# A change to a kernel

A Trainium2 kernel in raw Bass. Each change is traced through the code before it is run; then its result is given, and at the end why.

## The inputs

From the reference program:

~~~python
D_MODEL = 1024
BATCH = 1
SEQ = 512
DEPTH = 2
HEAD_DIM = 64
MOBA_HEADS = 8
SB_HEADS = 8
MOBA_WIDTH = MOBA_HEADS * HEAD_DIM
SB_WIDTH = SB_HEADS * HEAD_DIM
ATTN_IN = 3 * (MOBA_WIDTH + SB_WIDTH)
ATTN_OUT = MOBA_WIDTH + SB_WIDTH
MOBA_BLOCK = 256
MOBA_TOPK = 3
MOBA_Q_CHUNK = 32
SB_Q_BLOCK = 128
ROPE_THETA = 500000.0
ROPE_DIMS = HEAD_DIM // 4
GDN_HEADS = 8
GDN_HEAD_DIM = 128
GDN_WIDTH = GDN_HEADS * GDN_HEAD_DIM
GDN_IN = 4 * GDN_WIDTH + 2 * GDN_HEADS
GDN_CONV = 4
GDN_CHUNK = 64
FFN_HIDDEN = -(-8 * D_MODEL // (3 * 256)) * 256
N_EVEN = (DEPTH + 1) // 2
N_ODD = DEPTH // 2
EPS = 1e-6
GRID_W = 64
CTX_LEN = 256
N_GROUPS = 4
GROUP_W = D_MODEL // N_GROUPS
A_HEADS = GROUP_W // HEAD_DIM
A_KV_HEADS = A_HEADS // 2
A_WINDOW = 128
BLK = 128
CONV_CH = GROUP_W
CONV_K = 31
C_HEADS = GROUP_W // HEAD_DIM
C_QK_DIM = HEAD_DIM // 2
C_V_DIM = HEAD_DIM
D_HEADS = GROUP_W // HEAD_DIM
NA_KH = 8
NA_KW = 16
FFN_HIDDEN_2 = -(-8 * D_MODEL // (3 * 256)) * 256
def setup_inputs(seed=0):
    out = dict(first_inputs(seed))
    for name, value in second_inputs(seed + 1).items():
        if name != "x":
            out[name + "_2"] = value
    return out
def setup_inputs(seed=0):
    import zlib
    import numpy as np
    out = dict(_drawn_inputs(seed))
    spreads = {}
    factors = {'norm_mix_g': 2.925,
     'gdn_norm_g': 5.172,
     'attn_sink_2': 8.0,
     'conv_b_2': 8.0,
     'conv_ln_g_2': 3.568,
     'conv_ln_b_2': 21.39,
     'diff_lq1_2': 8.0,
     'diff_lk1_2': 8.0,
     'diff_lq2_2': 8.0,
     'diff_lk2_2': 8.0,
     'diff_subln_g_2': 4.237,
     'na_rpb_2': 44.154,
     'norm_ffn_g': 3.169}
    for name, (base, spread) in spreads.items():
        noise = np.random.default_rng([zlib.crc32(name.encode()), seed]).standard_normal(out[name].shape)
        drawn = base * np.exp(spread * noise) if base else spread * noise
        out[name] = jnp.asarray(drawn.astype(out[name].dtype))
    for name, factor in factors.items():
        out[name] = (out[name] * factor).astype(out[name].dtype)
    return out
~~~

## The kernel

This version passes the check below. Parts that the changes do not touch are left out, as marked.

~~~python
from contextlib import ExitStack
import numpy as np
import concourse.bass as bass
from concourse import mybir
F32 = mybir.dt.float32
F32R = mybir.dt.float32r
I32 = mybir.dt.int32
ALU = mybir.AluOpType
ACT = mybir.ActivationFunctionType
AX_X = mybir.AxisListType.X
P = 128
D = 1024
DC = D // P
T = 512
TC = 256
TA = T + TC
NT = T // P
F = 2816
FC = F // P
# ... lines 20 to 23 left out
SLOTS = 4
TILE = DC * 256
UP = FC // 2
# ... lines 27 to 55 left out
    for layer in range(4):
# ... lines 57 to 74 left out
def build_program(nc, w_tiles, d_tiles, xT, ctxT, positions, consts, params, rope_tables, bias_tables, outT):
    COUNT = {step[0]: step[2] for step in linear_plan()}
    G0, E0, at, read = {}, {}, 0, 8
# ... lines 78 to 80 left out
        G0[name], FROM[name] = at, FROM[again] if again else seen[kind]
# ... lines 82 to 86 left out
    with ctx:
        def sb(name, shape, dt=F32):
            return ctx.enter_context(nc.sbuf_tensor(name, shape, dt))
        def sem(name):
            return ctx.enter_context(nc.semaphore(name))
        with ExitStack() as rounded:
            RING_R = rounded.enter_context(nc.sbuf_tensor("RING_R", [P, SLOTS, TILE], F32R))
        ring = sb("ring", [P, SLOTS, TILE])
        X = sb("X", [P, DC, TA])
# ... lines 96 to 104 left out
        with ExitStack() as mixer:
            def part(name, shape, dt=F32):
                return mixer.enter_context(nc.sbuf_tensor(name, shape, dt))
# ... lines 108 to 114 left out
        with ExitStack() as ffn:
            def part(name, shape, dt=F32R):
                return ffn.enter_context(nc.sbuf_tensor(name, shape, dt))
            with ExitStack() as heads:
                O_HI = heads.enter_context(nc.sbuf_tensor("O_HI", [P, DC, TA], F32R))
                O_LO = heads.enter_context(nc.sbuf_tensor("O_LO", [P, DC, TA], F32R))
            with ExitStack() as hidden:
                HID_HI = hidden.enter_context(nc.sbuf_tensor("HID_HI", [P, UP, T], F32R))
                HID_LO = hidden.enter_context(nc.sbuf_tensor("HID_LO", [P, UP, T], F32R))
            with ExitStack() as side_in:
                side_in.enter_context(nc.sbuf_tensor("CTX_GAP", [P, 11 * TA], F32R))
                CTX_HI = side_in.enter_context(nc.sbuf_tensor("CTX_HI", [P, DC, TC], F32R))
                CTX_LO = side_in.enter_context(nc.sbuf_tensor("CTX_LO", [P, DC, TC], F32R))
            NORMED = part("NORMED", [P, DC, T], F32)
# ... lines 129 to 134 stand in the diff
            NORM_SUM = part("NORM_SUM", [P, TA], F32)
            NORM_SQ = part("NORM_SQ", [P, 2, TA], F32)
            part("GAP", [P, 3200 - 4 * TA])
            with ExitStack() as units:
                units.enter_context(nc.sbuf_tensor("UNIT_GAP", [P, 2 * TILE], F32R))
                U_HI = units.enter_context(nc.sbuf_tensor("U_HI", [P, 2, TILE // 2], F32R))
                U_LO = units.enter_context(nc.sbuf_tensor("U_LO", [P, 2, TILE // 2], F32R))
            W_HI, W_LO = part("W_HI", [P, 2, TILE]), part("W_LO", [P, 2, TILE])
            H_HI, H_LO = part("H_HI", [P, DC, T]), part("H_LO", [P, DC, T])
# ... lines 144 to 153 left out
        x_loaded = sem("x_loaded")
        ctx_loaded = sem("ctx_loaded")
        tile_loaded = [sem(f"tile_loaded{s}") for s in range(SLOTS)]
        tile_done = sem("tile_done")
# ... lines 158 to 166 left out
        def sig(name):
            if name not in scratch:
                scratch[name] = sem(name)
            return scratch[name]
# ... lines 171 to 177 left out
        def over_tiles(eng, n, body, chain=None):
# ... lines 179 to 194 left out
        def over_pairs(eng, n, first, second, chain=None, steps=0):
            base = chain.n if chain else 0
            with eng.Fori(0, n // 2) as i:
                if chain:
                    chain.n = i * (2 * steps) + base
                for v in range(2):
                    first(i * 2 + v, v, i)
                    second(i * 2 + v, v, i)
            if chain:
                chain.n = base + steps * n
# ... lines 205 to 223 left out
        def wait_tile(pe, name, u, i):
            g = G0[name] + u
            pe.wait_ge(tile_loaded[g % SLOTS], (i + g // SLOTS + 1) * 16)
            return g % SLOTS
        def pe_feature_tiles(pe, name, src, segs, n, first=0, chunks=2, nb=None, ready=None):
# ... lines 229 to 231 left out
            def body(t, u, i):
# ... lines 233 to 243 left out
                mm.then_inc(tile_done, 1)
            over_tiles(pe, n, body)
        def act_copy_tiles(act, name, dst, segs, n, first=0, chunks=2, nb=None, scale=1.0):
            g0 = G0[name] + first
# ... lines 248 to 250 left out
            def body(t, u, i):
                act.wait_ge(tile_done, t + (g0 + 1))
# ... lines 253 to 269 left out
        def act_token_tiles(act, name, dst, tokens, n, first, cols=256, nb=4, col0=0):
            g0 = G0[name] + first
# ... lines 272 to 280 left out
        SPLIT, _n = {}, 0
# ... lines 282 to 293 left out
        def side(name):
            return COUNT[name] > OWN[name]
        def parts_of(name):
            return DOWN if name.startswith("down") else TILE
        def round_tile(act, name, u, i, m, used=None):
# ... lines 299 to 307 left out
        def rest_tile(eng, name, u, i, m, used=None):
            g = G0[name] + u
            apart = 2 if side(name) else 1
            b = (SPLIT[name] + (u // apart if not isinstance(m, int) else m)) % 2
            eng.wait_ge(sig("tile_rounded"), m + (SPLIT[name] + PIECES))
            w = parts_of(name)
            eng.tensor_tensor(W_LO[:, b, 0:w], ring[:, g % SLOTS, 0:w], W_HI[:, b, 0:w].bitcast(F32),
                              ALU.subtract).then_inc(sig("tile_split"), 1)
        def opens(name):
            return name in NEXT.values() and name.startswith("up") and name.endswith("00")
        def over_own(eng, name, body, between=None, chain=None, steps=0, apart_first=False):
            pairs = side(name)
            n = OWN[name]
            per = 2 if pairs else SLOTS
            apart = SLOTS // per
            first = 1 if apart_first else 0
            def step(m, v, i):
                if pairs and between:
                    between(m, v * apart + 1, i)
                body(m, v * apart, i)
            for m in range(first):
                step(m, m, 0)
            rounds = (n - 1 - first) // per
            base = chain.n if chain else 0
            if rounds:
                with eng.Fori(0, rounds) as i:
                    if chain:
                        chain.n = i * (per * steps) + base
                    for v in range(first, first + per):
                        step(i * per + v, v, i)
            if chain:
                chain.n = base + per * steps * rounds
            for m in range(first + rounds * per, n):
                step(m, m, 0)
        def next_own(eng, name, split, m, u, i):
            if split is rest_tile and takes_rest(name) == "gpsimd" and eng is not nc.gpsimd:
                return
            n = OWN[name]
            if not isinstance(m, int) or m < n - 1:
                split(eng, name, u + (2 if side(name) else 1), i, m + 1)
            elif name in NEXT:
                split(eng, NEXT[name], 0, 0, 0, G0[name] + (2 if side(name) else 1) * (n - 2) + 1)
        def pe_three(pe, o, w, hi, lo, x_hi, x_lo, n, wait=None):
# ... lines 351 to 357 left out
        def pe_three_pair(pe, o, w, cols, hi, lo, x_hi, x_lo, n, wait=None, issued=None):
            for k in range(n):
                if wait:
                    wait(k)
                for j in range(2):
                    to = PS[:, o + j * 512:o + j * 512 + w]
                    mm = pe.matmul(to, hi[:, cols(k, j)], x_hi(k), start=k == 0, stop=False)
                    if issued:
                        issued(k, j, mm)
                    pe.matmul(to, hi[:, cols(k, j)], x_lo(k), start=False, stop=False)
                    mm = pe.matmul(to, lo[:, cols(k, j)], x_hi(k), start=False, stop=k == n - 1)
            return mm
        def tile_cols(k, j):
# ... lines 371 to 376 left out
        def pe_out(pe, name, segs):
# ... lines 378 to 384 left out
            for m in range(OWN[name]):
# ... lines 386 to 388 left out
                if m == 0:
                    (c0, w), later = segs[0], segs[1:]
                    for p0 in range(0, DC, side_by_side):
# ... lines 392 to 396 left out
                        for p in range(p0, p0 + side_by_side):
                            if p // 2 < PIECES - 1:
                                pe.wait_ge(sig("piece_split"), b_p + p // 2 + 1)
                            else:
                                pe.wait_ge(sig("tile_split"), SPLIT[name] + 1)
                            pe.wait_ge(sig("heads_split"), b + p + 1)
                            for j in range(2):
# ... lines 404 to 407 left out
                                if p == DC - 1 and not later:
                                    mm.then_inc(tile_done if j else sig("out_first_done"), 1)
                    if not later:
                        continue
                else:
                    pe.wait_ge(sig("tile_split"), SPLIT[name] + m + 1)
                for j in range(2):
# ... lines 415 to 417 left out
                    mm.then_inc(tile_done if j else sig("out_first_done"), 1)
# ... lines 419 to 422 left out
        def act_out(act, name, segs, chain):
# ... lines 424 to 428 left out
            for x in range(PIECES):
                round_piece(act, name, x, heads_order(name)[2 * x] // 2)
                for k in heads_order(name)[2 * x:2 * x + 2]:
# ... lines 432 to 435 left out
                    act.activation(O_HI[:, k, 0:width], H[:, k, 0:width], ACT.Copy).then_inc(sig("heads_rounded"), 1)
# ... lines 437 to 454 left out
        def round_piece(act, name, n, x):
            g, b = G0[name], SPLIT[name] % 2
            if n == 0:
                act.wait_ge(tile_loaded[g % SLOTS], (g // SLOTS + 1) * 16)
                act.wait_ge(tile_done, g)
            c = slice(x * TILE // PIECES, (x + 1) * TILE // PIECES)
            act.activation(W_HI[:, b, c], ring[:, g % SLOTS, c], ACT.Copy).then_inc(
                sig("tile_rounded") if n == PIECES - 1 else sig("piece_rounded"), 1)
        def rest_piece(pool, name, n, x):
            g, b = G0[name], SPLIT[name] % 2
            if n == PIECES - 1:
                pool.wait_ge(sig("tile_rounded"), SPLIT[name] + PIECES)
# ... lines 467 to 469 left out
            pool.tensor_tensor(W_LO[:, b, c], ring[:, g % SLOTS, c], W_HI[:, b, c].bitcast(F32), ALU.subtract).then_inc(
                sig("tile_split") if n == PIECES - 1 else sig("piece_split"), 1)
# ... lines 472 to 481 left out
        def dve_out(dve, name, gate, segs):
# ... lines 483 to 486 left out
            for p, k in enumerate(heads_order(name)):
# ... lines 488 to 490 left out
                dve.tensor_tensor(O_LO[:, k, 0:width], H[:, k, 0:width], O_HI[:, k, 0:width].bitcast(F32),
                                  ALU.subtract).then_inc(sig("heads_split"), 1)
            b = base("dve", "out_first_done", OWN[name])
            for m in range(OWN[name]):
                for j in range(2):
                    if j or len(segs) == 2:
                        dve.wait_ge(tile_done, G0[name] + m + 1)
# ... lines 498 to 504 left out
        def pe_up(pe, layer, name, w):
            e0 = E0[name]
            normed = wait_normed(pe) if name[-1] == "0" else None
            def product(m, u, i, beside=None):
                v = u // (2 if side(name) else 1)
                b = (SPLIT[name] + v) % 2
                pe.wait_ge(sig("tile_split"), m + (SPLIT[name] + 1))
                pe.wait_ge(evac_done, m + (e0 - 1))
                per = products_per_tile(layer + 1, half)
# ... lines 514 to 525 stand in the diff
                              ahead_of, issued).then_inc(tile_done, 2 if side(name) and isinstance(m, int) and m == UP - 1 else 1)
            half = int(name[-1])
            if side(name):
                if half == 0:
                    pe_rows(pe, layer + 1, name)
                product(0, 0, 0)
                with pe.Fori(0, (UP - 3) // 2) as i:
# ... lines 533 to 538 left out
        def act_up(act, name, w):
            g0, e0 = G0[name], E0[name]
            apart = 2 if side(name) else 1
            def body(m, u, i):
# ... lines 543 to 545 left out
                act.wait_ge(tile_done, i * SLOTS + (g0 + u + 1))
# ... lines 547 to 549 left out
                act.activation(HID_HI[:, bass.ds(m, 1), 0:w], HIDDEN[:, v:v + 1, 0:w], ACT.Copy).then_inc(sig("hidden_rounded"), 1)
            over_own(act, name, body, apart_first=opens(name))
        def dve_up(dve, layer, name, w, chain):
            apart = 2 if side(name) else 1
            b = base("dve", "gate_silu", UP)
# ... lines 555 to 561 stand in the diff
                dve.wait_ge(sig("hidden_rounded"), m + (b2 + 1))
# ... lines 563 to 573 stand in the diff
            def wait_hidden(k):
                if k in (0, UP - 1):
                    pe.wait_ge(sig("hidden_split"), b_h + (UP if k else UP - 1))
            def product(m, u, i):
                b, o = (SPLIT[name] + u) % 2, 1024 + (u % 2) * 512
                pe.wait_ge(sig("tile_split"), m + (SPLIT[name] + 1))
                pe.wait_ge(evac_done, m + (e0 - 1))
                col = lambda k: slice(k * P, (k + 1) * P)
                pe_three(pe, o, w, lambda k: W_HI[:, b, col(k)], lambda k: W_LO[:, b, col(k)],
# ... lines 583 to 602 left out
        def closing_columns(layer, name):
            return (T, TC) if name[-2] == "1" else (0, TA if layer == 1 else T)
# ... lines 605 to 611 stand in the diff
                over_own(pool, name, body, apart_first=opens(name))
        def act_round(act, name):
            over_own(act, name, lambda m, u, i: next_own(act, name, round_tile, m, u, i))
        def act_beside(act, layer, name, k):
            if name == "down201":
                act_split_chunk(act, NORMED_CTX, TC, MOD[:, layer % 2, 3 * DC:4 * DC, 1], k)
            elif name == "down211":
                act_split_chunk(act, NORMED_4, T, MOD[:, (layer + 1) % 2, 0:DC, 0], k, bufs=4)
        def dve_beside(dve, layer, name, k):
            if name == "down201":
                if k == 0:
                    dve.wait_ge(sig("norm_rstd"), RSTD_NO["up200"])
# ... lines 624 to 637 left out
        def act_down(act, layer, name, chain):
# ... lines 639 to 647 left out
            for m in range(DC + 1):
                if m < DC:
                    next_own(act, name, round_tile, m, m, 0)
                elif name == "down211":
                    first_in_halves(act, LAST)
                elif both:
                    round_in(act, 2, 0, done)
                if m:
                    act.wait_ge(evac_done, E0[name] + m)
                    if both:
                        act_both_square(act, m - 1)
# ... lines 659 to 665 stand in the diff
                return
            act_rstd(act, closing_bank(name), c0, width, chain)
            act_beside(act, layer, name, DC - 1)
        def pool_down(pool, layer, name):
# ... lines 670 to 673 left out
            for m in range(DC):
                if takes_rest(name) == "gpsimd":
                    next_own(pool, name, rest_tile, m, m, 0)
                if m >= 2:
                    pool_add(pool, m - 1, width)
        def dve_down(dve, layer, name, gate, c0, w, chain):
            g0 = G0[name]
            after = "after_" + name
            def body(m, u, i):
                next_own(dve, name, rest_tile, m, u, i)
                if after in G0 and isinstance(m, int) and m == DC - 2:
# ... lines 685 to 690 stand in the diff
                                         scalar=gate[:, bass.ds(m, 1)], in1=X[:, bass.ds(m, 1), c0:c0 + w],
                                         op0=ALU.mult, op1=ALU.add).then_inc(evac_done, 1)
            if not closes(name):
                over_own(dve, name, body)
                return
            for m in range(DC):
                if name == "down101" and m >= 2:
                    dve_both_add(dve, m - 1)
                body(m, m, 0)
# ... lines 700 to 705 stand in the diff
        def act_square(act, k, c0, w):
            b = base("act", "norm_added", DC - 2) if k == 0 else BASE["act", "norm_added"] - (DC - 2)
# ... lines 708 to 711 left out
            act.activation(to, X[:, k, c0:c0 + w], ACT.Square).then_inc(sig("norm_squared"), 1)
# ... lines 713 to 747 left out
        def act_both_square(act, k):
# ... lines 749 to 751 left out
            act.activation(to, X[:, k, 0:T], ACT.Square, scale=BOTH_SCALE[:, k:k + 1]).then_inc(sig("both_squared"), 1)
# ... lines 753 to 783 left out
        def act_split_chunk(act, normed, w, shift, k, hi=H_HI, bufs=DC):
            act.wait_ge(sig("split_norm_scaled"), base("act", "split_norm_scaled", 1) + 1)
            act.activation(hi[:, k, 0:w], normed[:, k % bufs, 0:w], ACT.Identity, bias=shift[:, k:k + 1]).then_inc(
                sig("split_norm_rounded"), 1)
        def round_second(act, name, n):
            apart = 2 if side(name) else 1
            g, b = G0[name] + apart, (SPLIT[name] + 1) % 2
            if n == 0:
                act.wait_ge(tile_loaded[g % SLOTS], (g // SLOTS + 1) * 16)
                act.wait_ge(tile_done, G0[name])
            c = slice(n * TILE // 4, (n + 1) * TILE // 4)
# ... lines 795 to 804 stand in the diff
            dve_scaled_chunk(dve, NORMED, 0, T, gain, 0, rstd=rstd)
            dve_scaled_chunk(dve, NORMED, 0, T, gain, 1, rstd=rstd)
            for k in range(DC):
                if name == "attn_in" and k in FIRST_PIECES:
                    rest_first_piece(dve, FIRST_PIECES.index(k))
# ... lines 810 to 815 stand in the diff
        def round_first_piece(act, n):
            g, c = G0["attn_in"], piece_cols(n)
            if n == 0:
                act.wait_ge(tile_loaded[g % SLOTS], (g // SLOTS + 1) * 16)
            act.activation(W_HI[:, 0, c], ring[:, g % SLOTS, c], ACT.Copy).then_inc(sig("tile_rounded"), 1)
        def rest_first_piece(dve, n):
            g, c = G0["attn_in"], piece_cols(n)
            dve.wait_ge(sig("tile_rounded"), n + 1)
            ins = dve.tensor_tensor(W_LO[:, 0, c], ring[:, g % SLOTS, c], W_HI[:, 0, c].bitcast(F32), ALU.subtract)
            if n == PIECES - 1:
                ins.then_inc(sig("tile_split"), 1)
        def dve_scaled_chunk(dve, normed, c0, w, gain, k, bufs=DC, rstd=None):
# ... lines 828 to 830 left out
        def dve_rest_chunk(dve, normed, w, shift, k, hi=H_HI, lo=H_LO, bufs=DC):
# ... lines 832 to 834 left out
            dve.scalar_tensor_tensor(out=lo[:, k, 0:w], in0=normed[:, k % bufs, 0:w], scalar=shift[:, k:k + 1],
                                     in1=hi[:, k, 0:w].bitcast(F32), op0=ALU.add,
                                     op1=ALU.subtract).then_inc(sig("chunk_normed"), 1)
        def vectors(layer, first=True):
# ... lines 839 to 858 left out
        def dve_row_tile(dve, layer, name, n, u, i):
            g = G0[name] + u
            dve.wait_ge(sig("rows_spread"), 2 * layer if layer else 1)
            dve.wait_ge(tile_loaded[g % SLOTS], (i + g // SLOTS + 1) * 16)
            vs = len(vectors(layer, name[-1] == "0"))
            for v in range(vs):
                for j in range(2):
                    d = base("dve", "row_product", 1)
                    if d >= 2:
                        dve.wait_ge(sig("row_product"), d - 1)
                    ins = dve.tensor_tensor_reduce(out=ROW_DUMPS[d % 2], in0=ring[:, g % SLOTS, j * 1024:(j + 1) * 1024], in1=ROWS[v if layer else 1],
                                                   scale=1.0, scalar=0.0, op0=ALU.mult, op1=ALU.add,
                                                   accum_out=MOD[:, layer % 2, n * 2 + j:n * 2 + j + 1, v])
                    ins.then_inc(sig("row_product"), 1)
        def pe_ada0(pe):
# ... lines 874 to 877 left out
            pe.drain().then_inc(tile_done, ADA_START)
# ... lines 879 to 895 left out
        def pe_attn_in(pe):
            e0 = E0["attn_in"]
            normed = wait_normed(pe)
            def start(m, v):
                if not isinstance(m, int) or m:
                    pe.wait_ge(sig("tile_split"), m + (SPLIT["attn_in"] + 1))
                pe.wait_ge(evac_done, m + (e0 - 1))
                return W_HI[:, (SPLIT["attn_in"] + v) % 2, :], W_LO[:, (SPLIT["attn_in"] + v) % 2, :]
            def features(m, v):
                hi, lo = start(m, v)
                pe_three_pair(pe, v * 1024, T, tile_cols, hi, lo, lambda k: H_HI[:, k, :], lambda k: H_LO[:, k, :],
                              DC, normed if isinstance(m, int) and m == 0 else None).then_inc(tile_done, 2)
# ... lines 908 to 912 left out
            for m in range(8, 12):
                hi, lo = start(m, m % 2)
                for a in range(NT):
                    tok, col = slice(a * P, (a + 1) * P), lambda k: slice(k * 256, (k + 1) * 256)
                    mm = pe_three(pe, (m % 2) * 1024 + a * 256, 256, lambda k: H_HI[:, k, tok], lambda k: H_LO[:, k, tok],
                                  lambda k: hi[:, col(k)], lambda k: lo[:, col(k)], DC)
                mm.then_inc(tile_done, 3)
        def act_sines(act, chain):
# ... lines 921 to 923 left out
            act.activation(SIN1, SIN1, ACT.Copy, scale=const("sign")).then_inc(sig("angles_done"), 1)
# ... lines 925 to 937 stand in the diff
                    act.wait_ge(ctx_loaded, 16)
                if m == 9:
                    act.wait_ge(evac_done, E0["attn_in"] + 8)
                    act.activation(QK1[:, 8:12, :], QK1[:, 8:12, :], ACT.Copy, scale=0.125)
                if m == 11:
                    act_sines(act, chain)
                act.wait_ge(tile_done, g0 + attn_at(m) + 1)
                act.activation(V1[:, :, (m - 8) * 256:(m - 7) * 256],
                               PS[:, (m % 2) * 1024:(m % 2 + 1) * 1024].rearrange("p (a c) -> p a c", a=NT),
                               ACT.Copy).then_inc(evac_done, 1)
        def dve_attn_in(dve, chain):
            for m in range(8):
                dve_row_tile(dve, 0, "attn_in", m + ADA_START, 2 * m + 1, 0)
            for m in range(8, 12):
                for n, u in attn_ada(m):
                    dve_row_tile(dve, 0, "attn_in", n, u, 0)
                if m == 8:
                    dve_angles(dve, chain, COS1, 0.25)
                if m == 9:
# ... lines 957 to 963 stand in the diff
            dve.wait_ge(sig("row_product"), b)
# ... lines 965 to 972 left out
        def dve_ada_end(dve, layer, name, chain, tiles=ADA):
# ... lines 974 to 1578 left out
        def act_stick(act, chain):
# ... lines 1580 to 1593 left out
            def copy(h):
                off = (h % 2) * 64
                act.wait_ge(sig("stick_heads_ready"), h + 1)
                act.activation(H[off:off + 64, 4 + h // 2, 0:T], PS[off:off + 64, 3072:3072 + T],
                               ACT.Copy).then_inc(sig("stick_heads_copied"), 1)
# ... lines 1599 to 1654 left out
        QEXP = HF[:, 4096 + 8 * P:4096 + 12 * P]
        SEL = lambda v, c, h: v[:, c * GH + h:c * GH + h + 1]
# ... lines 1657 to 1681 stand in the diff
                           ACT.Copy).then_inc(sig("half_rounded"), 1)
        def rest_half(pool, p, j):
            pool.wait_ge(sig("half_rounded"), p * 2 + (j + 1))
# ... lines 1685 to 1693 stand in the diff
            return v[:, c * P:(c + 1) * P]
        def by_chunk(v):
# ... lines 1696 to 1703 left out
        def pe_gdn_in(pe):
            e0 = E0["gdn_in"]
            normed = wait_normed(pe)
            def half(p, j, o, start=None):
                pe.wait_ge(sig("half_split"), p * 2 + (j + 1))
                col = lambda k: slice(k * P, (k + 1) * P)
                return pe_three(pe, o, T, lambda k: U_HI[:, j, col(k)], lambda k: U_LO[:, j, col(k)],
                                lambda k: H_HI[:, k, :], lambda k: H_LO[:, k, :], DC, start)
# ... lines 1712 to 1731 left out
                    mm = pe.matmul(blk(products_bank(h), c), k(c), k(c), start=True, stop=True)
                mm.then_inc(sig("products_ready"), 1)
# ... lines 1734 to 1745 stand in the diff
                        mm = pe.transpose(PS[:, 3584 + a * P:3584 + (a + 1) * P], GATES[:, a * P:(a + 1) * P], ident)
                    mm.then_inc(sig("gates_turned"), 1)
                if p >= 9 and p < 13:
                    system(2 * (p - 9))
                half(p, 1, o + 512).then_inc(tile_done, 1)
# ... lines 1751 to 1758 left out
        def act_gdn_in(act, chain):
            g0 = G0["gdn_in"]
# ... lines 1761 to 1766 left out
            def decay(h):
# ... lines 1768 to 1770 left out
                ins.then_inc(sig("gaps_ready"), 1)
# ... lines 1772 to 1782 stand in the diff
                if p == 4:
                    act.activation(GATES, src[:, 0, :], ACT.Copy).then_inc(evac_done, 1)
                    act.wait_ge(evac_done, E0["gdn_in"] + p + 1)
                    act.drain().then_inc(sig("gates_copied"), 1)
                    silu(3)
                elif p < 13:
                    n = CONVOLVED.index(p)
                    act.wait_ge(sig("convolved"), n + 7)
                    act.activation(CONV_IN[n % 2][:, :, 3:3 + T], src, ACT.Copy).then_inc(evac_done, 1)
# ... lines 1792 to 1797 left out
                if p == 5:
                    act.wait_ge(sig("gates_turned"), 1)
                    act.activation(AB, PS[:, 3584:4096].rearrange("p (c n) -> p c n", c=NT)[:, :, 0:2 * GH],
                                   ACT.Copy).then_inc(sig("ab_copied"), 1)
# ... lines 1802 to 1821 left out
        def pool_gdn_in(pool):
# ... lines 1823 to 1827 left out
            for p in range(17):
                if 5 <= p < 9:
# ... lines 1830 to 1833 left out
                        pool.wait_ge(sig("l2_summed"), x)
# ... lines 1835 to 1841 stand in the diff
                if p < 16:
                    rest_half(pool, p + 1, 1)
                if 9 <= p < 13:
# ... lines 1845 to 1850 stand in the diff
            w = par("gconv").rearrange("p (k n) -> p k n", k=4)
# ... lines 1852 to 2028 left out
        def act_gdn_inverse(act):
# ... lines 2030 to 2052 left out
            def half(h):
                act.wait_ge(sig("half_product"), h + 1)
                if h == 0:
                    act.wait_ge(sig("halves_cleared"), 3)
                if h >= 3:
                    act.wait_ge(sig("half_update"), h - 2)
                to, src = by_chunk(HALVES[h % 3]), by_chunk(bank(h % 2))
                act.activation(to[:, :, 0:64], src[:, :, 0:64], ACT.Copy)
                act.activation(to[64:P, :, 64:P], src[64:P, :, 64:P], ACT.Copy).then_inc(sig("half_copied"), 1)
# ... lines 2062 to 2260 left out
        def dve_gdn_out(dve):
            dve.wait_ge(sig("o_rstd"), 1)
            dve.wait_ge(sig("gates_moved"), GH)
            def normed(h):
# ... lines 2265 to 2337 left out
        def pe_in(pe, layer):
            b = base("pe", "in_split", len(IN_HALVES))
            normed, ctx_normed = wait_normed(pe), wait_normed(pe)
# ... lines 2341 to 2671 left out
        def _(sp):
            sp.dma_start(PR[:, :], params).then_inc(params_loaded, 16)
            sp.dma_start(CN[:, 0:2 * P], consts[:, 0:2 * P]).then_inc(params_loaded, 16)
# ... lines 2675 to 2680 left out
                    return sig("tile_split"), SPLIT[name] + m + 1
# ... lines 2682 to 2687 left out
                    return sig("tile_split"), i * (SLOTS // apart) + (SPLIT[name] + u // apart + 1)
                return tile_done, i * SLOTS + (G0[name] + u + 1)
            order = [(name, t) for name, _, n, _, _, _ in linear_plan() for t in range(n)]
            for name, kind, n, _, step, _ in linear_plan():
                src, width = (w_tiles, TILE) if kind == "w" else (d_tiles, DOWN)
                def load(u, i, last):
                    if last:
                        sp.wait_ge(*read_off(*last))
                    slot = (G0[name] + u) % SLOTS
                    sp.dma_start(ring[:, slot:slot + 1, 0:width],
                                 src[bass.ds((i * SLOTS + u) * step + FROM[name], 1), :, :]
                                 .rearrange("a p c -> p a c")).then_inc(tile_loaded[slot], 16)
                def load_one(t):
                    g = G0[name] + t
                    if t == 0 and name == "gdn_out":
                        sp.wait_ge(sig("vnew_ready"), 2 * NT)
                    if t == 1 and name == "gdn_out":
                        sp.wait_ge(sig("out_ready"), 2 * NT)
                    if t == 2 and name in ("attn_out", "out2", "out3"):
                        tasks = causal_tasks() if name == "attn_out" else mixer_tasks(int(name[3]))
                        q_items = len(pair_table(tasks)[1])
# ... lines 2709 to 2718 stand in the diff
                    load_one(t)
                    if name == "attn_in" and t == 0:
                        sp.dma_start(CN[:, 2 * P:], consts[:, 2 * P:]).then_inc(consts_loaded, 16)
                    if name == "attn_in" and t == 1:
                        sp.dma_start(POS.bitcast(I32), positions.to_broadcast([P, T])).then_inc(tables_loaded, 16)
                        sp.dma_start(X[:, :, T:TA], ctxT).then_inc(ctx_loaded, 16)
                if name == "attn_in":
                    with sp.Fori(1, 5) as i:
# ... lines 2727 to 2738 left out
            for k in range(DC):
                sp.wait_ge(sig("out_normed"), k + 1)
                sp.dma_start(outT[:, k, :], H[:, k, 0:T]).then_inc(stored, 16)
            sp.wait_ge(stored, 16 * DC)
# ... lines 2743 to 2777 left out
        def _(act):
# ... lines 2779 to 2783 left out
            for layer in range(4):
                segs = SEG1 if layer < 2 or layer == LAST else SEG2
                if layer == 0:
                    act.preload_act_table_set("natural_log_exp_and_others")
                    act.wait_ge(x_loaded, 16)
# ... lines 2789 to 2792 left out
                    for n in range(2):
# ... lines 2794 to 2803 stand in the diff
                    act_ctx_norm(act, mod[:, 0:DC, 1])
# ... lines 2805 to 2890 left out
        def _(pool):
            ph = Phase()
            for layer in range(4):
                segs = SEG1 if layer < 2 or layer == LAST else SEG2
                if layer == 0:
# ... lines 2896 to 2900 left out
                    ph.end(pool)
# ... lines 2902 to 2908 stand in the diff
                    ph.end(pool)
# ... lines 2910 to 2991 left out
    for layer in range(4):
# ... lines 2993 to 3079 left out
~~~

## The check

Each version is built for the chip and then run in the instruction-level simulator with its race detector on. The run must end, and the outputs must be finite and agree with the reference within bounds. A version can fail by a data race, a semaphore race, a deadlock, NaN or inf, wrong values, a read of memory that it has not written, or a refusal by the build. The simulator fills memory that was never written with NaN and refuses most reads of bytes that still belong to an earlier tile.

## Change 1, to the kernel above

~~~diff
--- before.py
+++ after.py
@@ -129,6 +129,8 @@
             part("HIDDEN_REST", [P, (2 * UP - DC) * T])
             with ExitStack() as side_norm:
                 NORMED_CTX = side_norm.enter_context(nc.sbuf_tensor("NORMED_CTX", [P, DC, TC], F32))
+            with ExitStack() as first_rest:
+                GDN_LO = first_rest.enter_context(nc.sbuf_tensor("GDN_LO", [P, TILE], F32R))
             GATED = part("GATED", [P, 2, T], F32)
             HIDDEN = part("HIDDEN", [P, 2, T], F32)
             NORM_RSTD = part("NORM_RSTD", [P, TA], F32)
@@ -514,12 +516,12 @@
                 def ahead_of(k):
                     if normed and (not side(name) or isinstance(m, int) and m == 0):
                         normed(k)
-                    if side(name) and k == 4 and not (isinstance(m, int) and m == 0):
+                    if side(name) and k == DC - 1 and not (isinstance(m, int) and m == 0):
                         pe.wait_ge(sig("row_product"), products_until(layer + 1, half) + (m - 1) * per + per)
                     if side(name) and k == DC - 1 and isinstance(m, int) and m == UP - 1:
                         pe.wait_ge(sig("row_product"), products_until(layer + 1, half) + m * per + per)
                 def issued(k, j, mm):
-                    if side(name) and k == 4 and j == 0 and not (isinstance(m, int) and m == 0):
+                    if side(name) and k == DC - 1 and j == 0 and not (isinstance(m, int) and m == 0):
                         mm.then_inc(tile_done, 1)
                 pe_three_pair(pe, (v % 2) * 1024, w, tile_cols, W_HI[:, b, :], W_LO[:, b, :],
                               lambda k: H_HI[:, k, 0:w], lambda k: H_LO[:, k, 0:w], DC,
@@ -555,7 +557,10 @@
             b2 = base("dve", "hidden_rounded", UP)
             def body(m, u, i):
                 v = u // apart % 2
-                next_own(dve, name, rest_tile, m, u, i)
+                if opens(name) and isinstance(m, int) and m == 0:
+                    rest_second(dve, name)
+                else:
+                    next_own(dve, name, rest_tile, m, u, i)
                 dve.wait_ge(sig("gate_silu"), m + (b + 1))
                 dve.tensor_tensor(HIDDEN[:, v, 0:w], GATED[:, v, 0:w], PS[:, v * 1024 + 512:v * 1024 + 512 + w],
                                   ALU.mult).then_inc(evac_done, 1)
@@ -563,11 +568,14 @@
                 dve.tensor_tensor(HID_LO[:, bass.ds(m, 1), 0:w], HIDDEN[:, v:v + 1, 0:w],
                                   HID_HI[:, bass.ds(m, 1), 0:w].bitcast(F32), ALU.subtract).then_inc(sig("hidden_split"), 1)
             if not side(name):
-                over_own(dve, name, body)
+                over_own(dve, name, body, apart_first=opens(name))
                 return
             for m in range(UP):
-                dve_row_tile(dve, layer + 1, name, m + int(name[-1]) * (UP + 1), 2 * m + 1, 0)
+                if m or not opens(name):
+                    dve_row_tile(dve, layer + 1, name, m + int(name[-1]) * (UP + 1), 2 * m + 1, 0)
                 body(m, 2 * m, 0)
+                if m == 0 and opens(name):
+                    dve_row_tile(dve, layer + 1, name, int(name[-1]) * (UP + 1), 1, 0)
         def pe_down(pe, layer, name, w):
             e0 = E0[name]
             b_h = base("pe", "hidden_split", UP)
@@ -605,7 +613,7 @@
         def pool_rest(pool, name):
             def body(m, u, i):
                 if opens(name) and isinstance(m, int) and m == 0:
-                    rest_second(pool, name)
+                    return
                 else:
                     next_own(pool, name, rest_tile, m, u, i)
             if takes_rest(name) == "gpsimd":
@@ -659,7 +667,11 @@
                     if both and m == DC:
                         round_in(act, 2, 1, done)
                         act_both_rstd(act, chain)
+                    if name == "down001" and m == DC - 1:
+                        round_first_gdn(act)
                     act_square(act, m - 1, c0, width)
+                    if name == "down001" and m == DC - 1:
+                        round_second_gdn(act)
                     if m < DC:
                         act_beside(act, layer, name, m - 1)
             if both:
@@ -685,6 +697,8 @@
                     dve_row_tile(dve, layer + 1, after, int(name[-1]) * (UP + 1) + UP, 0, 0)
                 if closes(name) and m:
                     dve_beside(dve, layer, name, m - 1)
+                if name == "down001" and m == DC - 1:
+                    rest_first_gdn(dve)
                 dve.wait_ge(tile_done, i * SLOTS + (g0 + u + 1))
                 o = 1024 + (u % 2) * 512
                 dve.scalar_tensor_tensor(out=X[:, bass.ds(m, 1), c0:c0 + w], in0=PS[:, o:o + w].rearrange("p (a c) -> p a c", a=1),
@@ -700,6 +714,8 @@
             dve_beside(dve, layer, name, DC - 1)
             if after in G0:
                 dve_ada_end(dve, layer + 1, after, chain)
+            if name == "down001":
+                rest_half(dve, 1, 0)
             if name == "down101":
                 dve_both_gain(dve, chain)
                 dve_first_rests(dve, 2)
@@ -795,10 +811,8 @@
             ins = act.activation(W_HI[:, b, c], ring[:, g % SLOTS, c], ACT.Copy)
             if n == 3:
                 ins.then_inc(sig("tile_rounded"), 1)
-        def rest_second(pool, name):
-            pool.wait_ge(sig("chunk_normed"), CHUNKS[name])
-            rest_tile(pool, name, 2 if side(name) else 1, 0, 1)
-        CHUNKS = {"up000": 2 * DC, "up100": 4 * DC, "up200": 7 * DC, "up300": 11 * DC}
+        def rest_second(dve, name):
+            rest_tile(dve, name, 2 if side(name) else 1, 0, 1)
         def dve_split_norm(dve, name, gain, shift):
             rstd = BOTH_RSTD if name == "in2" else None
             dve.wait_ge(sig("norm_rstd"), RSTD_NO[name])
@@ -810,6 +824,8 @@
                 dve_rest_chunk(dve, NORMED, T, shift, k)
                 if k + 2 < DC:
                     dve_scaled_chunk(dve, NORMED, 0, T, gain, k + 2, rstd=rstd)
+            if name == "attn_in":
+                rest_second(dve, name)
         FIRST_PIECES = (0, 1, 3, 5)
         def piece_cols(n):
             return slice(n * TILE // PIECES, (n + 1) * TILE // PIECES)
@@ -925,13 +941,18 @@
             act.preload_act_table_set("natural_log_exp_and_others")
         def act_attn_in(act, chain):
             g0 = G0["attn_in"]
-            def features(m, v, i):
-                next_own(act, "attn_in", round_tile, m, 2 * v, i)
-                act.wait_ge(tile_done, i * 4 + (g0 + 2 * v + 1))
+            def features(m, v, u, i):
+                if not isinstance(m, int) or m:
+                    next_own(act, "attn_in", round_tile, m, u, i)
+                act.wait_ge(tile_done, i * SLOTS + (g0 + u + 1))
                 act.activation(QK1[:, bass.ds(m * 2, 2), :],
                                PS[:, v * 1024:(v + 1) * 1024].rearrange("p (j c) -> p j c", j=2),
                                ACT.Copy).then_inc(evac_done, 1)
-            over_pairs(act, 8, features, lambda m, v, i: None)
+            features(0, 0, 0, 0)
+            with act.Fori(0, 3) as i:
+                features(i * 2 + 1, 1, 2, i)
+                features(i * 2 + 2, 0, 4, i)
+            features(7, 1, 14, 0)
             for m in range(8, 12):
                 attn_next(act, round_tile, m)
                 if m == 8:
@@ -957,7 +978,11 @@
                     dve_angles(dve, chain, SIN1, 0.0)
             dve_first_end(dve, chain, 2 * ADA_START, 2 * ADA)
         def pool_attn_in(pool):
-            over_pairs(pool, 8, lambda m, v, i: next_own(pool, "attn_in", rest_tile, m, 2 * v, i), lambda m, v, i: None)
+            pool.wait_ge(sig("tile_split"), SPLIT["attn_in"] + 2)
+            with pool.Fori(0, 3) as i:
+                next_own(pool, "attn_in", rest_tile, i * 2 + 1, 2, i)
+                next_own(pool, "attn_in", rest_tile, i * 2 + 2, 4, i)
+            next_own(pool, "attn_in", rest_tile, 7, 14, 0)
             for m in range(8, 12):
                 attn_next(pool, rest_tile, m)
         def dve_first_end(dve, chain, a, b):
@@ -1657,25 +1682,26 @@
         def gdn_chunk(p):
             return 8 + 2 * p if p < 4 else 2 * (p - 5) if p < 9 else 2 * p - 2
         CONVOLVED = [0, 1, 2, 3, 5, 6, 7, 8, 9, 10, 11, 12]
-        def round_halves(act, t, u, i):
-            g = G0["gdn_in"] + u
+        def round_first_gdn(act):
+            g = G0["gdn_in"]
+            act.wait_ge(tile_loaded[g % SLOTS], (g // SLOTS + 1) * 16)
+            act.wait_ge(tile_done, G0["down001"] + DC - 1)
+            act.activation(W_HI[:, 0, :], ring[:, g % SLOTS, :], ACT.Copy).then_inc(sig("half_rounded"), 2)
+        def rest_first_gdn(dve):
+            dve.wait_ge(sig("half_rounded"), 2)
+            dve.tensor_tensor(GDN_LO[:, :], ring[:, G0["gdn_in"] % SLOTS, :], W_HI[:, 0, :].bitcast(F32),
+                              ALU.subtract).then_inc(sig("half_split"), 2)
+        def round_second_gdn(act):
+            g = G0["gdn_in"] + 1
+            act.wait_ge(tile_loaded[g % SLOTS], (g // SLOTS + 1) * 16)
             for j in range(2):
-                if j == 0:
-                    act.wait_ge(tile_loaded[g % SLOTS], (i + g // SLOTS + 1) * 16)
-                if isinstance(t, int) and t == 0:
-                    act.wait_ge(tile_done, G0["gdn_in"])
-                else:
-                    if j == 0:
-                        act.wait_ge(sig("half_done"), t)
-                    else:
-                        act.wait_ge(tile_done, t + G0["gdn_in"])
                 act.activation(U_HI[:, j, :].rearrange("p (k c) -> p k c", k=DC), half_tile(g % SLOTS, j),
                                ACT.Copy).then_inc(sig("half_rounded"), 1)
         def round_half(act, p, j):
             g = G0["gdn_in"] + p
             if j == 0:
                 act.wait_ge(tile_loaded[g % SLOTS], (g // SLOTS + 1) * 16)
-                act.wait_ge(sig("half_done"), p)
+                act.wait_ge(sig("half_done"), p - 1)
             else:
                 act.wait_ge(tile_done, p + G0["gdn_in"])
             act.activation(U_HI[:, j, :].rearrange("p (k c) -> p k c", k=DC), half_tile(g % SLOTS, j),
@@ -1685,9 +1711,6 @@
             pool.tensor_tensor(U_LO[:, j, :].rearrange("p (k c) -> p k c", k=DC), half_tile((G0["gdn_in"] + p) % SLOTS, j),
                                U_HI[:, j, :].rearrange("p (k c) -> p k c", k=DC).bitcast(F32),
                                ALU.subtract).then_inc(sig("half_split"), 1)
-        def rest_halves(pool, t, u):
-            for j in range(2):
-                rest_half(pool, t, j)
         def half_tile(slot, j):
             return ring[:, slot, :].rearrange("p (k c) -> p k c", k=DC)[:, :, j * P:(j + 1) * P]
         def blk(v, c):
@@ -1734,12 +1757,17 @@
             for p in range(17):
                 pe.wait_ge(evac_done, e0 + p - 1)
                 o = p % 2 * 1024
+                if p == 0:
+                    pe.wait_ge(sig("half_split"), 2)
+                    pe_three_pair(pe, o, T, tile_cols, W_HI[:, 0, :], GDN_LO, lambda k: H_HI[:, k, :], lambda k: H_LO[:, k, :],
+                                  DC, normed).then_inc(tile_done, 1)
+                    continue
                 if p == 4:
                     half(p, 0, o).then_inc(sig("half_done"), 1)
                     pe.wait_ge(sig("half_split"), 2 * p + 2)
                     pe.drain().then_inc(tile_done, 1)
                     continue
-                half(p, 0, o, normed if p == 0 else None).then_inc(sig("half_done"), 1)
+                half(p, 0, o).then_inc(sig("half_done"), 1)
                 if p == 5:
                     pe.wait_ge(sig("gates_copied"), 1)
                     for a in range(NT):
@@ -1772,11 +1800,11 @@
                 act.wait_ge(sig("gaps_ready"), h + 1)
                 act.activation(LOWER[:, h, :], LOWER[:, h, :], ACT.Exp, scale=-1.0).then_inc(sig("decay_ready"), 1)
             for p in range(17):
-                if p < 16:
+                if 0 < p < 16:
                     round_half(act, p + 1, 0)
                 if 9 <= p < 13:
                     decay(2 * (p - 9))
-                if p < 16:
+                if 0 < p < 16:
                     round_half(act, p + 1, 1)
                 src = PS[:, p % 2 * 1024:p % 2 * 1024 + 1024].rearrange("p (j c) -> p j c", j=2)
                 act.wait_ge(tile_done, p + g0 + 1)
@@ -1835,7 +1863,9 @@
                     for n in range(2):
                         k = GQ[:, 8 + 2 * x + n, :]
                         pool.tensor_tensor(SQUARES[n], k, k, ALU.mult).then_inc(sig("l2_squared"), 1)
-                if p < 16:
+                if p == 0:
+                    pool.wait_ge(sig("chunk_normed"), 3 * DC)
+                elif p < 16:
                     rest_half(pool, p + 1, 0)
                 if 9 <= p < 13:
                     masked(2 * (p - 9))
@@ -1845,6 +1875,7 @@
                     masked(2 * (p - 9) + 1)
         def dve_gdn_in(dve, chain):
             e0 = E0["gdn_in"]
+            dve.wait_ge(tile_done, G0["gdn_in"] + 1)
             dve.memset(CONV_IN[0][:, :, 0:3], 0.0)
             dve.memset(CONV_IN[1][:, :, 0:3], 0.0).then_inc(sig("convolved"), 8)
             dve.wait_ge(sig("convolved"), 8)
@@ -2709,10 +2740,9 @@
                         sp.wait_ge(sig("pair_maxima_scored"), base("sp", "pair_maxima_scored", q_items) + q_items)
                     load(t, 0, (*order[g - SLOTS], 0) if g >= SLOTS else None)
                 if name == "ada0":
-                    for t in range(SLOTS):
-                        load_one(t)
-                    sp.dma_start(X[:, :, 0:T], xT).then_inc(x_loaded, 16)
-                    for t in range(SLOTS, n):
+                    for t in range(n):
+                        if t == SLOTS - 1:
+                            sp.dma_start(X[:, :, 0:T], xT).then_inc(x_loaded, 16)
                         load_one(t)
                     continue
                 for t in range(min(n, SLOTS)):
@@ -2794,10 +2824,9 @@
                         round_first_piece(act, n)
                 mod = MOD[:, layer % 2, :, :]
                 if layer < 2:
-                    if layer == 1:
-                        round_halves(act, 0, 0, 0)
                     act_split_norm(act, T, mod[:, 0:DC, 0], layer == 1, None if layer else
-                                   lambda k: round_first_piece(act, 2 + k // 2) if k in (0, 2) else None)
+                                   lambda k: round_first_piece(act, 2 + k // 2) if k in (0, 2) else None,
+                                   None if layer else "attn_in")
                 else:
                     if layer < LAST:
                         act_split_norm(act, T, mod[:, 0:DC, 0], False, lambda k: act_block_rstd(act, chain, k))
@@ -2902,7 +2931,6 @@
                     pool_pairs(pool, causal_tasks())
                     ph.end(pool)
                 elif layer == 1:
-                    rest_halves(pool, 0, 0)
                     pool_gdn_in(pool)
                     pool.wait_ge(sig("half_split"), 34)
                     pool.memset(XT_ROWS, 0.0).then_inc(sig("x_cleared"), 1)
~~~

### Trace

1. Inventory, in diff order.
- New `GDN_LO` [P, 2048] F32R, overlaid after HIDDEN_REST.
- `pe_up`: row-product wait and extra `tile_done` move from k 4 to k 7.
- `dve_up`: `rest_second` at m 0; first row tile after body 0; `apart_first` in the loop.
- `pool_rest`: returns at m 0.
- `act_down`/`dve_down`: gdn tile 0 and the first half of tile 1 are split, and its second half is rounded, during down001.
- `rest_second`: now DVE, without the `chunk_normed` wait; `dve_split_norm` calls it for attn_in.
- `act_attn_in`/`pool_attn_in`: loops re-cut, m 0 peeled.
- gdn: W_HI/GDN_LO for tile 0; `half_done` shifts by one; tile 1 is pre-rounded; DVE waits before clearing CONV_IN.
- SP: xT is queued before ada0 tile 3. Layer 0 passes "attn_in" to `act_split_norm`; `round_halves` and `rest_halves` go.

2. Where does `GDN_LO` lie? NORMED plus HIDDEN_REST is DC\*T + (22-8)\*T = 22\*512 elements, exactly HID_HI plus HID_LO. `GDN_LO` then covers GATED (1024) and HIDDEN (1024), exactly 2048. It is written at down001 m 7. GATED's and HIDDEN's last reader is DVE itself, ahead of the last `hidden_split`, which PE awaits before the `tile_done` that DVE waits for in down001. ACT's last read of HIDDEN precedes `hidden_rounded`, on which DVE waited in up001. Of these buffers PE reads only HID at that time. The bytes are free.

3. Who could overwrite `W_HI[:, 0]` or `GDN_LO` before PE reads them at p 0? Mixer buffers share this memory. DVE's CONV_IN clears, which lie over `W_HI[:, 0]` and not over `GDN_LO`, now follow `dve.wait_ge(tile_done, G0["gdn_in"] + 1)`, which PE posts on the last matmul of p 0. ACT's first copy follows `tile_done >= g0 + 1` too. The openings of `act_gdn_in` and `pool_gdn_in` (1761-1766, 1823-1827) are left out, so an early write there cannot be judged.

4. Is W_HI[:, 0] free at `round_first_gdn`? Down tile m uses half (SPLIT + m) % 2. SPLIT's lines are left out; own counts of 12, 4, 11, 8, 11 would give 46, even, though the 4 for attn_out is not printed. Then tile 6 sits in half 0 and tile 7 in half 1. ACT waits `tile_done >= G0["down001"] + 7`, so tiles 0 to 6 are finished. Tile 7 stays untouched in half 1.

5. U_HI and U_LO start after a gap of 2\*TILE, the size of W_HI. U_HI is therefore W_LO[:, 0], and U_LO is W_LO[:, 1]. `round_second_gdn` writes U_HI after the wait for tile 6, whose rest was in half 0. `rest_half(dve, 1, 0)` writes U_LO[:, 0], in tile 7's rest; the loop before it ended on `dve.wait_ge(tile_done, g0 + 8)`. Pool writes U_LO[:, 1] after `chunk_normed >= 3 * DC`, posted by DVE later still. Ordered.

6. Gdn counts. `half_rounded`: +2, +1, +1 gives 4. `half_split`: DVE +2, DVE +1, Pool +1 gives 4. PE waits 2 for p 0, 3 and 4 for p 1. Could Pool's increment satisfy the wait for 3? Pool's `chunk_normed` wait needs DVE chunks issued after `rest_half(dve, 1, 0)`; the Trainium skill's PSUM page makes the VectorE queue strict FIFO, and its VectorE page has the next op follow the DRAIN. No. At the end 2 + 16\*2 = 34, which Pool expects.

7. `half_done`: p 0 posts none. For p 2 ACT waits 1, posted by half(1, 0). For p 5 it waits 4, posted by half(4, 0); p 4 waits `half_split` 10 before its drain. For p 16 it waits 15. U_HI[:, 0] is free each time. The j 1 wait, `tile_done >= p + G0`, still means tile p-1 is finished.

8. Can the early rounding deadlock? ACT at m 7 needs gdn tiles 0 and 1. With one after_down001 tile in between, their slots belonged to down tiles 5 and 6, finished by then. DVE's `rest_first_gdn` needs ACT, which needs `evac_done` E0+7, posted by DVE at m 6. No cycle. `GDN_LO[:, cols]` is a legal F32R SBUF operand, and the pair writes columns 0 and 512, two different banks. Tile columns k\*256 + j\*128 match `half_tile`.

9. Removed `round_halves` also waited `tile_done >= G0["gdn_in"]` before ACT wrote H_HI. PE last read H_HI in up001; ACT's evac waits in down001 are later than that. Covered.

10. attn_in. `round_second` uses tile 2, half 1, and the fifth `tile_rounded`; `rest_tile` with m 1 waits 1 + 0 + PIECES, with four first pieces. Its placement inside `act_split_norm` is left out. DVE posts `tile_split` 2, and Pool waits 2 before posting 3, so the increments have one order. Pool trips: i 0 rests own 2 (u 4, half 0) and own 3 (u 6, half 1); i 2 rests own 6 and 7; the tail rests own 8 at u 16. ACT waits g0+1, then 4i+g0+3 and 4i+g0+5, then g0+15, matching 2m+1 for each m. There are eight `evac_done`, as before.

11. up names. DVE's `rest_second` is issued before product 0. Could Pool's tile 2 post `tile_split` before DVE's tile 1? Pool needs ACT's rounding of tile 2, in ACT body 1; ACT body 0 ends by copying HIDDEN[0], made by DVE after `rest_second`. The wait before that copy is in left-out lines, but it must follow DVE's product for the data to be right. The old `chunk_normed` gate is replaced by DVE's program order. W_LO of tile 1 is free because `round_second` waits `tile_done >= G0[name]`.

12. Row tiles. Product 0 waits for no row. DVE then does body 0, row 0, row 1. Product 1 stops before k 7 for row 0, posts +1 there and +1 at its end: g0+3, which ACT awaits. Middle m 5 waits for row 4, done earlier. At m 10 both waits fall at k 7; row 10 precedes body 10, and the +2 ends the count at 22. SP's slot for row m frees in product m-1, which needs only row m-2. No cycle.

13. Unpaired `dve_up`: step 0, then two rounds with m 1 to 8, then 9 and 10. At v 4, u 4 gives half 0 for m 4 and 8. Matches ACT's loop.

14. SP: xT goes out once, since t reaches 3; the old code already loaded four tiles. Its queue position carries no dependency.

15. Weighing: no fault is found. The riskiest access is PE's read of `W_HI[:, 0]` at p 0, closed against the CONV_IN clears by DVE's wait on `tile_done`. The left-out openings and SPLIT's parity leave some doubt. The forecast is that the version should pass.

Verdict before the run: it passes the check (chance of passing: 77 in 100).

### Result

The version passed the check. It also gave the right result on a Trainium2 chip.

## Why change 1 passed

A near version failed with a semaphore race:

~~~text
SemaphoreRace: Pool (I-22649) increments semaphore 118:tile_split from 2 to 3 and is not ordered after PE (I-1164)'s wait for it >= 2, which can be met by DVE (I-18614) (incremented it to 2) and also by this update: on hardware the wait may pass after either.
~~~

From that version to this one:

~~~diff
--- before.py
+++ after.py
@@ -979,4 +979,5 @@
             dve_first_end(dve, chain, 2 * ADA_START, 2 * ADA)
         def pool_attn_in(pool):
+            pool.wait_ge(sig("tile_split"), SPLIT["attn_in"] + 2)
             with pool.Fori(0, 3) as i:
                 next_own(pool, "attn_in", rest_tile, i * 2 + 1, 2, i)
~~~

The weak point is who makes `tile_split` reach 2 in `attn_in`. DVE's last first piece raises it to 1 and its new `rest_second` to 2. PE's tile 1 waits for `m + (SPLIT["attn_in"] + 1)`, that is 2, before it reads the second half of `W_HI` and `W_LO`. Pool, which now begins with own tile 2, raises it to 3.

Pool's rest of tile 2 waits for ACT's rounding, and ACT does that after `tile_done` shows tile 0 finished. In `start` tile 0 has no wait on `tile_split`, and DVE issues the first pieces and the chunks that tile 0 reads before its `rest_second`, so this chain never includes `rest_second`. Pool's increment could then bring the count to 2 while the rest of tile 1 was unwritten.

The near version lacks just `pool.wait_ge(sig("tile_split"), SPLIT["attn_in"] + 2)`. Its message names the three parties: DVE's increment to 2, Pool's from 2 to 3, and PE's wait for 2. With the line, Pool cannot add before the count is 2, so its update can no longer be what meets PE's wait. The deciding rule comes from the message: an increment that could also meet a wait must be ordered after it or after the increments that meet it.

In the kernel before the change Pool made the rest of tile 1 as well as the later ones, so one queue ordered these increments. The chip run of this version gave the right result; the near version on a chip is not run.

The trace in hindsight. The forecast was right. Step 10 decided it: "DVE posts `tile_split` 2, and Pool waits 2 before posting 3" is the line the near version lacks, though the step did not show how Pool could otherwise come first. Steps 3, 4, 8, 10 and 11 rested partly on left-out lines: the openings of the gdn functions, the `SPLIT` parity, the tile between `down001` and `gdn_in`, the place of `round_second`, and the wait before ACT's `HIDDEN` copy. The pass settles these for the simulator's checks, and the chip run adds a correct result.

To carry over. When a change moves one tile's split to another engine while both engines increment the same counting semaphore, check that the later engine's first increment is ordered after the moved one or after the wait that counts it. A chain through a third and fourth engine helps only if it proves the moved increment done or comes after that wait, for instance through the moved increment itself or a later compute or drain increment of that engine.
